# A change to a kernel

A Trainium2 kernel in Tile. Each change is traced through the code before it is run; then its result is given, and at the end why.

## The inputs

From the reference program:

~~~python
D_MODEL = 1024
BATCH = 1
SEQ = 2048
DEPTH = 1
CTX_LEN = 256
GRID_W = 64
W_CONV = D_MODEL
W_LRU = D_MODEL
LRU_BLOCKS = 8
LRU_BW = W_LRU // LRU_BLOCKS
CONV_A_WIDTH = 3
CONV_B_WIDTH = 4
LRU_C = 8.0
RMS_EPS = 1e-6
PROJ_WIDTHS = (W_CONV, W_CONV, W_CONV, W_CONV, W_LRU, W_LRU, D_MODEL, D_MODEL)
SPLIT_POINTS = tuple(int(v) for v in np.cumsum(PROJ_WIDTHS)[:-1])
D_IN = int(sum(PROJ_WIDTHS))
kernel_name = "hybrid_shortconv_rglru_dit_block"
_drawn_inputs = setup_inputs
def setup_inputs(seed: int = 0) -> dict:
    key = jax.random.key(seed)
    ks = jax.random.split(key, 20)
    f32 = jnp.float32
    nrm = lambda k, shape, s: jax.random.normal(k, shape, f32) * s
    x = nrm(ks[0], (BATCH, SEQ, D_MODEL), 1.0)
    c = nrm(ks[1], (BATCH, D_MODEL), 1.0)
    ctx = nrm(ks[2], (BATCH, CTX_LEN, D_MODEL), 1.0)
    c_ctx = nrm(ks[3], (D_MODEL,), 1.0)
    w_ada = nrm(ks[4], (DEPTH, D_MODEL, 3 * D_MODEL), D_MODEL ** -0.5)
    b_ada = nrm(ks[5], (DEPTH, 3 * D_MODEL), 0.02)
    norm_g = 1.0 + nrm(ks[6], (DEPTH, D_MODEL), 0.05)
    w_in = nrm(ks[7], (DEPTH, D_MODEL, D_IN), D_MODEL ** -0.5)
    conv3_w = nrm(ks[8], (DEPTH, CONV_A_WIDTH, W_CONV), CONV_A_WIDTH ** -0.5)
    conv4_w = nrm(ks[9], (DEPTH, CONV_B_WIDTH, W_LRU), CONV_B_WIDTH ** -0.5)
    conv4_b = nrm(ks[10], (DEPTH, W_LRU), 0.02)
    lru_wr = nrm(ks[11], (DEPTH, 2, LRU_BLOCKS, LRU_BW, LRU_BW), LRU_BW ** -0.5)
    lru_br = nrm(ks[12], (DEPTH, 2, W_LRU), 0.02)
    lru_wi = nrm(ks[13], (DEPTH, 2, LRU_BLOCKS, LRU_BW, LRU_BW), LRU_BW ** -0.5)
    lru_bi = nrm(ks[14], (DEPTH, 2, W_LRU), 0.02)
    a_pow = jax.random.uniform(ks[15], (DEPTH, 2, W_LRU), f32, 0.9, 0.999)
    base = a_pow ** (1.0 / LRU_C)
    lru_lambda = jnp.log(base) - jnp.log1p(-base)
    w_out_a = nrm(ks[16], (DEPTH, W_CONV, D_MODEL), W_CONV ** -0.5)
    w_out_b = nrm(ks[17], (DEPTH, W_LRU, D_MODEL), W_LRU ** -0.5)
    w_o = nrm(ks[18], (DEPTH, D_MODEL, D_MODEL), D_MODEL ** -0.5)
    final_g = 1.0 + nrm(ks[19], (D_MODEL,), 0.05)
    return {"x": x, "c": c, "ctx": ctx, "c_ctx": c_ctx, "w_ada": w_ada, "b_ada": b_ada,
            "norm_g": norm_g, "w_in": w_in, "conv3_w": conv3_w, "conv4_w": conv4_w,
            "conv4_b": conv4_b, "lru_wr": lru_wr, "lru_br": lru_br, "lru_wi": lru_wi,
            "lru_bi": lru_bi, "lru_lambda": lru_lambda, "w_out_a": w_out_a,
            "w_out_b": w_out_b, "w_o": w_o, "final_g": final_g}
def setup_inputs(seed=0):
    import zlib
    import numpy as np
    out = dict(_drawn_inputs(seed))
    spreads = {}
    factors = {'ctx': 10.762, 'lru_br': 26.868, 'lru_bi': 8.0}
    for name, (base, spread) in spreads.items():
        noise = np.random.default_rng([zlib.crc32(name.encode()), seed]).standard_normal(out[name].shape)
        drawn = base * np.exp(spread * noise) if base else spread * noise
        out[name] = __import__('jax').numpy.asarray(drawn.astype(out[name].dtype))
    for name, factor in factors.items():
        out[name] = (out[name] * factor).astype(out[name].dtype)
    return out
~~~

## The kernel

This version passes the check below.

~~~python
from contextlib import ExitStack
import concourse.bass as bass
import concourse.tile as tile
from concourse import mybir
from concourse._compat import with_exitstack
F32 = mybir.dt.float32
F32R = mybir.dt.float32r
AF = mybir.ActivationFunctionType
ALU = mybir.AluOpType
PSUM = bass.MemoryType.PSUM
P = 128
D = 1024
K = D // P
SEQ = 2048
CTX = 256
T = 512
NT = SEQ // T
ROW = 64
EPS = 1e-6
PARAMS = (("g", K), ("bada", 3 * K), ("w3", 3 * K), ("w4", 4 * K), ("b4", K), ("br", 2 * K),
          ("bi", 2 * K), ("lam", 2 * K), ("fg", K), ("c", K), ("cc", K))
NPAR = sum(n for _, n in PARAMS)
@with_exitstack
def trunk(ctx: ExitStack, tc: tile.TileContext, par, eye2, xT, ctxT, wada, wgate, crow, win, woa, wob, wo, lru, out):
    nc = tc.nc
    act, dve, pe = nc.scalar, nc.vector, nc.tensor
    A = act.activation
    def load(dst, src):
        nc.sync.dma_start(out=dst, in_=src)
    def stt(o, a, s, b, op0, op1, **kw):
        dve.scalar_tensor_tensor(o, a, s, b, op0=op0, op1=op1, **kw)
    M, AD, SU = ALU.mult, ALU.add, ALU.subtract
    ps = ctx.enter_context(tc.tile_pool(name="ps", bufs=6, space=PSUM))
    bd = ctx.enter_context(tc.tile_pool(name="bd", bufs=2, space=PSUM))
    cst = ctx.enter_context(tc.tile_pool(name="cst", bufs=1))
    big = ctx.enter_context(tc.tile_pool(name="big", bufs=4))
    wp = ctx.enter_context(tc.tile_pool(name="wp", bufs=2))
    def acc(name):
        return ps.tile([P, T], F32, tag="acc", name=name)
    h_dram = tc.dram_tile([2, P, K, T], F32, name="h_dram")
    pk_dram = tc.dram_tile([K, 2, P, 3, T], F32, name="pk_dram")
    yl_dram = tc.dram_tile([K, NT, P, T], F32, name="yl_dram")
    pa_dram = tc.dram_tile([K, NT, P, T], F32, name="pa_dram")
    ctx.enter_context(tc.manual_schedule())
    pr = cst.tile([P, NPAR], F32, name="pr")
    load(pr, par)
    eye = cst.tile([2, 2], F32, name="eye")
    load(eye, eye2)
    pv, o = {}, 0
    for nme, n in PARAMS:
        pv[nme] = pr[:, o:o + n]
        o += n
    def col(nme, j):
        return pv[nme][:, j:j + 1]
    ones = cst.tile([P, P], F32, name="ones")
    dve.memset(ones, 1.0)
    epsd = cst.tile([P, 1], F32, name="epsd")
    dve.memset(epsd, EPS)
    sc = cst.tile([P, K, 2], F32, name="sc")
    A(sc[:, :, 0], pv["c"], AF.Sigmoid)
    A(sc[:, :, 1], pv["cc"], AF.Sigmoid)
    dve.tensor_mul(sc[:, :, 0], sc[:, :, 0], pv["c"])
    dve.tensor_mul(sc[:, :, 1], sc[:, :, 1], pv["cc"])
    ns = cst.tile([P, 2 * K], F32, name="ns")
    hs = cst.tile([P, 2 * K], F32, name="hs")
    st = cst.tile([P, K, 2], F32, name="st")
    ab = cst.tile([P, 2, 2, K], F32, name="ab")
    gate = cst.tile([P, K], F32, name="gate")
    order = []
    for hf in range(2):
        for c in range(K):
            order += [win[4 * K + c], win[2 * K + c], win[c], win[K + c], win[3 * K + c]]
        order += [win[6 * K + d] for d in range(K)]
        order += [woa[d] for d in range(K)]
    for hf in range(2):
        order += [win[5 * K + c] for c in range(K)]
        order += [win[7 * K + d] for d in range(K)]
        order += [wob[d] for d in range(K)]
        order += [wo[d] for d in range(K)]
    raws, parts, special = {}, {}, {}
    def fetch(i):
        if i < len(order) and i not in raws:
            raws[i] = wp.tile([P, K, P], F32, tag="wr", name=f"wr{i}")
            load(raws[i], order[i])
    def split(i):
        if i >= len(order):
            return
        fetch(i)
        if i in special:
            hi, lo = special[i]()
        else:
            hi = wp.tile([P, K, P], F32R, tag="wh", name=f"wh{i}")
            lo = wp.tile([P, K, P], F32R, tag="wl", name=f"wl{i}")
        A(hi, raws[i], AF.Copy)
        dve.tensor_sub(lo, raws[i], hi)
        parts[i] = (hi, lo)
        fetch(i + 1)
    def gemm(dst, w, x, passes=(0, 1, 2), ks=range(K)):
        (wh, wl), (xh, xl) = w, x
        for j in passes:
            a, b = ((wh, xh), (wl, xh), (wh, xl))[j]
            for k in ks:
                pe.matmul(dst, a[:, k, :], b[:, k, :], start=j == 0 and k == 0, stop=j == 2 and k == K - 1)
    def unit(i, t, x, mid=None):
        a = acc(f"a{i}_{t}")
        if mid:
            gemm(a, parts[i], x[t], (0,))
            mid()
            gemm(a, parts[i], x[t], (1, 2))
        else:
            gemm(a, parts[i], x[t])
        return a
    def rsq(dst, ss, tmp):
        A(dst, ss, AF.Ln, bias=epsd, scale=1.0 / D)
        A(dst, dst, AF.Exp, scale=-0.5)
        stt(tmp, dst, -0.5 / D, dst, M, M)
        stt(tmp, ss, D * EPS, tmp, AD, M)
        stt(dst, tmp, 1.5, dst, AD, M)
    def bcast_sum(src):
        a = acc("ss")
        n = src.shape[-1]
        pe.matmul(a[:, :n], ones, src, start=True, stop=True)
        return a[:, :n]
    def pq(tag, name, dt=F32R):
        return big.tile([P, K, T], dt, tag=tag, name=name)
    def pair(tag, name):
        return [(pq(tag, f"{name}{t}h"), pq(tag, f"{name}{t}l")) for t in range(2)]
    lag = []
    def flush():
        while lag:
            lag.pop(0)()
    def put(dst, k, x):
        hi, lo = dst[0][:, k, :], dst[1][:, k, :]
        A(hi, x, AF.Copy)
        lag.append(lambda: dve.tensor_sub(lo, x, hi))
    def put_h(dst, k, x):
        hi, lo = dst[0][:, k, :], dst[1][:, k, :]
        b = ab[:, 0, 1, k:k + 1]
        A(hi, x, AF.Identity, bias=b)
        lag.append(lambda: stt(lo, x, b, hi, AD, SU))
    def mod(x, rs, k, v=0):
        stt(x, x, ab[:, v, 0, k:k + 1], rs, M, M)
    hT = pair("P", "hA")
    cxs = ExitStack()
    cx = cxs.enter_context(tc.tile_pool(name="cx", bufs=1))
    hc = cx.tile([P, K, CTX], F32, name="hc")
    xs = [pq("Q", f"xs{t}", F32) for t in range(2)]
    qt = pq("Q", "qt", F32)
    rss = [qt[:, 0, :], qt[:, 1, :], qt[:, 2, :CTX]]
    w23 = []
    def square(x, n, key, j):
        sq = qt[:, key:K:K - 1 - key, :n] if j == 0 else qt[:, 3 + 2 * (j % 2):5 + 2 * (j % 2), :n]
        A(sq, x[:, 2 * j:2 * j + 2, :], AF.Square)
        return sq
    def sums(x, n, key):
        s2 = square(x, n, key, 0)
        for j in range(1, K // 2):
            dve.tensor_add(s2, s2, square(x, n, key, j))
        dve.tensor_add(rss[key], rss[key], qt[:, K - 1, :n])
    def newton(key, n, b):
        tmp_, r = qt[:, K - 1, :n], rss[key]
        stt(tmp_, r, -0.5 / D, r, M, M)
        stt(tmp_, b, D * EPS, tmp_, AD, M)
        stt(r, tmp_, 1.5, r, AD, M)
    def hmod(t, *ks):
        for k in ks:
            mod(xs[t][:, k, :], rss[t], k)
    def hput(t, *ks):
        for k in ks:
            put_h(hT[t], k, xs[t][:, k, :])
    def los(n):
        for _ in range(n):
            lag.pop(0)()
    def rln(key, b):
        A(rss[key], b, AF.Ln, bias=epsd, scale=1.0 / D)
        A(rss[key], rss[key], AF.Exp, scale=-0.5)
    def hcmod(k):
        mod(hc[:, k, :], rss[2], k, 1)
        A(hc[:, k, :], hc[:, k, :], AF.Identity, bias=ab[:, 1, 1, k:k + 1])
    def wdest(j):
        def f():
            if not w23:
                w23.append(pq("Q", "w23"))
            return [w23[0][:, :, (2 * j + h) * P:(2 * j + h + 1) * P] for h in range(2)]
        return f
    def wdest4():
        w = pq("Q", "w4x")
        return w[:, :, 0:P], w[:, :, P:2 * P]
    special[2], special[3], special[4] = wdest(0), wdest(1), wdest4
    with tc.tile_pool(name="s0", bufs=1) as s0:
        wcs = {}
        def xload(t):
            for j in range(2):
                k = slice(j * K // 2, (j + 1) * K // 2)
                load(xs[t][:, k, :], xT[t, :, k, :])
        def wload(m, mid=None):
            wcs[m] = s0.tile([P, K, 4 * P], F32, tag="wc", name=f"wc{m}", bufs=2)
            for j in range(2):
                k = slice(j * K // 2, (j + 1) * K // 2)
                load(wcs[m][:, k, :], wada[m, :, k, :])
                if mid and j == 0:
                    xload(0)
        wload(0)
        wload(1, "x0")
        lam = pv["lam"]
        t0 = s0.tile([P, 2 * K], F32, name="t0")
        t1 = s0.tile([P, 2 * K], F32, name="t1")
        q = s0.tile([P, 2 * K], F32, name="q")
        stt(t0, lam, -1.0, lam, M, ALU.max)
        A(t0, t0, AF.Exp, scale=-1.0)
        dve.tensor_scalar(q, t0, 2.0, None, op0=AD)
        dve.reciprocal(q, q)
        dve.tensor_mul(q, q, t0)
        dve.tensor_mul(t0, q, q)
        dve.memset(t1, 1.0 / 19)
        for j in range(17, 0, -2):
            dve.tensor_mul(t1, t1, t0)
            dve.tensor_scalar(t1, t1, 1.0 / j, None, op0=AD)
        dve.tensor_mul(t1, t1, q)
        dve.tensor_scalar(q, lam, -1.0, 0.0, op0=M, op1=ALU.max)
        stt(t1, t1, 2.0, q, M, AD)
        dve.tensor_scalar(ns, t1, -8.0, None, op0=M)
        dve.tensor_scalar(hs, t1, 4.0, None, op0=M)
        rows = {}
        def matvec(m, ks=range(K)):
            if 0 in ks:
                rows[m] = acc(f"row{m}")[:2, :]
            for k in ks:
                pe.matmul(rows[m], sc[:, k, :], wcs[m][:, k, :], start=k == 0, stop=k == K - 1)
        def evac(m):
            r = rows[m]
            rows[m] = s0.tile([2, 4 * P], F32, tag="rows", name=f"rows{m}", bufs=2)
            A(rows[m], r, AF.Copy)
        def turn(m):
            mv = bd.tile([P, T], F32, tag="bd", name="mods")[:, :8].rearrange("p (a j v) -> p a j v", a=2, j=2)
            for a in range(2):
                for j in range(2):
                    q_ = (2 * a + j) * P
                    pe.matmul(mv[:, a, j, :], rows[m][:, q_:q_ + P], eye, start=True, stop=True)
            k = 2 * m
            for v in range(2):
                s_, b_ = ab[:, v, 0, k:k + 2], ab[:, v, 1, k:k + 2]
                dve.tensor_add(s_, mv[:, 0, :, v], pv["bada"][:, K + k:K + k + 2])
                dve.tensor_add(b_, mv[:, 1, :, v], pv["bada"][:, k:k + 2])
                stt(s_, s_, 1.0, pv["g"][:, k:k + 2], AD, M)
        matvec(0)
        wload(2)
        evac(0)
        sums(xs[0], T, 0)
        matvec(1, range(4))
        turn(0)
        matvec(1, range(4, 6))
        b0 = bcast_sum(rss[0])
        rln(0, b0)
        matvec(1, range(6, K))
        wload(3)
        fetch(0)
        fetch(1)
        load(hc, ctxT)
        xload(1)
        evac(1)
        newton(0, T, b0)
        matvec(2, range(5))
        turn(1)
        matvec(2, range(5, K))
        hmod(0, 0, 1)
        hput(0, 0, 1)
        hmod(0, 2, 3)
        evac(2)
        hput(0, 2, 3)
        los(4)
        matvec(3, range(4))
        turn(2)
        matvec(3, range(4, K))
        hmod(0, 4, 5)
        split(0)
        hput(0, 4, 5)
        los(2)
        split(1)
        evac(3)
        sums(hc, CTX, 2)
        aL, aG = acc("aL"), acc("aG")
        k6, k8 = range(6), range(6, K)
        def lg(p_, ks):
            for i, a in enumerate((aL, aG)):
                gemm(a, parts[i], hT[0], (p_,), ks)
        lg(0, k6)
        turn(3)
        hmod(0, 6, 7)
        hput(0, 6, 7)
        los(2)
    lg(1, k6)
    b2 = bcast_sum(rss[2])
    lg(0, k8)
    lg(1, k8)
    lg(2, range(K))
    for half in range(2):
        base = half * 7 * K
        ya = []
        with tc.tile_pool(name=f"lp{half}", bufs=1) as lp:
            def lt(tag, bufs=1, shape=(P, T), dt=F32):
                return lp.tile(list(shape), dt, tag=tag, name=tag, bufs=bufs)
            def scan(o, a, u, init):
                dve.tensor_tensor_scan(o, a, u, init, op0=M, op1=AD)
            wrs = {}
            def bd_fetch(c):
                if c < K:
                    wrs[c] = lt("br", 1, (P, 4, P))
                    load(wrs[c], lru[c])
            bd_fetch(0)
            late = []
            def step(c):
                S = {}
                i0 = base + 5 * c
                def bd_split():
                    S["bw"] = lt("bh", 1, (P, 4, P), F32R), lt("bl", 1, (P, 4, P), F32R)
                    A(S["bw"][0], wrs[c], AF.Copy)
                    dve.tensor_sub(S["bw"][1], wrs[c], S["bw"][0])
                    bd_fetch(c + 1)
                def conv4(a, xc, r):
                    A(xc, a, AF.Identity, scale=col("w4", 2 * K + c), bias=col("b4", c))
                    av = a.rearrange("p (g r) -> p g r", r=r)
                    xv = xc.rearrange("p (g r) -> p g r", r=r)
                    stt(xv[:, :, 2:], av[:, :, :r - 2], col("w4", c), xv[:, :, 2:], M, AD)
                    stt(xv[:, :, 1:], av[:, :, :r - 1], col("w4", K + c), xv[:, :, 1:], M, AD)
                    stt(xv[:, :, :r - 1], av[:, :, 1:], col("w4", 3 * K + c), xv[:, :, :r - 1], M, AD)
                def split_x(xc):
                    n = xc.shape[-1]
                    xh, xl = lt("xh", 1, dt=F32R)[:, :n], lt("xl", 1, dt=F32R)[:, :n]
                    A(xh, xc, AF.Copy)
                    dve.tensor_sub(xl, xc, xh)
                    S["x"] = (xh, xl)
                def alloc_gates(t, n=T):
                    pk = lt("pk", 2, (P, 3, T))
                    if n == T or c:
                        r = [lt(x) for x in ("rf", "if", "af", "rb")]
                    else:
                        r = [lt("sg", 2), lt("sg", 2), lt("af"), lt("cn", 2)]
                    S[t, 0] = [x[:, :n] for x in r[:3]]
                    S[t, 1] = [r[3][:, :n], pk[:, 1, :n], pk[:, 0, :n]]
                    S[t] = pk
                def bdmm(t, d, n=T):
                    (bh, bl), (xh, xl) = S["bw"], S["x"]
                    S["g"] = g = []
                    p_ = bd.tile([P, T], F32, tag="bd", name="bdp") if n < T else None
                    for j in range(2):
                        if n < T:
                            q_ = p_[:, j * n:(j + 1) * n]
                        else:
                            q_ = bd.tile([P, T], F32, tag="bd", name="bdp")
                        for m, (w, v) in enumerate(((bh, xh), (bl, xh), (bh, xl))):
                            pe.matmul(q_, w[:, 2 * d + j, :], v, start=m == 0, stop=m == 2)
                        g.append(q_)
                def sig(t, d):
                    for q_, dst, b in zip(S["g"], S[t, d], ("br", "bi")):
                        A(dst, q_, AF.Sigmoid, bias=col(b, d * K + c))
                def decay(t):
                    for d in range(2):
                        r, i, a = S[t, d]
                        A(a, r, AF.Exp, scale=ns[:, d * K + c:d * K + c + 1])
                        A(r, r, AF.Tanh, scale=hs[:, d * K + c:d * K + c + 1])
                    for d in range(2):
                        A(S[t, d][0], S[t, d][0], AF.Sqrt)
                def drive(t, xc, d):
                    r, i, a = S[t, d]
                    dve.tensor_mul(i, i, xc)
                    stt(r, a, 1.0, r, AD, M)
                    dve.tensor_mul(i, i, r)
                def cx_gemm(w=None):
                    a = acc("ac")[:, :CTX]
                    for k in range(K):
                        pe.matmul(a, (raws[i0] if w is None else w)[:, k, :], hc[:, k, :], start=k == 0, stop=k == K - 1)
                    S["xcc"] = lt("xc" if c else "gc", 2)[:, :CTX]
                    conv4(a, S["xcc"], CTX)
                    split_x(S["xcc"])
                def cx_bd():
                    alloc_gates("c", CTX)
                    for d in range(2):
                        bdmm("c", d, CTX)
                        sig("c", d)
                def cx_scan():
                    pk = S["c"]
                    drive("c", S["xcc"], 0)
                    r, i, a = S["c", 0]
                    scan(pk[:, 2, :CTX], a, i, 0.0)
                    dve.tensor_copy(st[:, c, 0:1], pk[:, 2, CTX - 1:CTX])
                    drive("c", S["xcc"], 1)
                    r, i, a = S["c", 1]
                    scan(i[:, ::-1], a[:, ::-1], i[:, ::-1], 0.0)
                    dve.tensor_copy(st[:, c, 1:2], i[:, 0:1])
                def conv_x(t, a):
                    S["xc", t] = lt("xc", 2)
                    conv4(a, S["xc", t], ROW)
                def gc(t, a):
                    S["gc", t] = lt("gc", 2)
                    A(S["gc", t], a, AF.Copy)
                def scans(t):
                    pk = S[t]
                    drive(t, S["xc", t], 0)
                    r, i, a = S[t, 0]
                    init = st[:, c, 0:1] if t == 0 else S[0][:, 2, T - 1:T]
                    scan(pk[:, 2, :], a, i, init)
                    drive(t, S["xc", t], 1)
                    if half == 0:
                        load(pk_dram[c, t], pk)
                    if t == 1:
                        dve.tensor_copy(st[:, c, 0:1], pk[:, 2, T - 1:T])
                        if half == 1:
                            for tt in (1, 0):
                                pk = S[tt]
                                init = st[:, c, 1:2] if tt else S[1][:, 1, 0:1]
                                scan(pk[:, 1, ::-1], pk[:, 0, ::-1], pk[:, 1, ::-1], init)
                                dve.tensor_add(pk[:, 2, :], pk[:, 2, :], pk[:, 1, :])
                                load(yl_dram[c, 2 + tt], pk[:, 2, :])
                            dve.tensor_copy(st[:, c, 1:2], S[0][:, 1, 0:1])
                def conv3(t, a):
                    cv = S["gc", t]
                    dve.tensor_mul(cv, a, cv)
                    y = S["y", t] = lt("cn", 2)
                    dve.tensor_scalar(y, cv, col("w3", K + c), None, op0=M)
                    cv_, yv = (z.rearrange("p (g r) -> p g r", r=ROW) for z in (cv, y))
                    stt(yv[:, :, 1:], cv_[:, :, :ROW - 1], col("w3", c), yv[:, :, 1:], M, AD)
                    stt(yv[:, :, :ROW - 1], cv_[:, :, 1:], col("w3", 2 * K + c), yv[:, :, :ROW - 1], M, AD)
                def gb(t, a):
                    dve.tensor_mul(S["y", t], S["y", t], a)
                def zs(t, a):
                    sg = S["sg", t] = lt("sg", 2)
                    A(sg, a, AF.Sigmoid)
                def zp(t, a):
                    sg = S["sg", t]
                    dve.tensor_mul(sg, sg, a)
                    dve.tensor_mul(S["y", t], S["y", t], sg)
                    flush()
                    if not ya:
                        ya.extend(pair("Q", f"ya{half}"))
                    put(ya[t], c, S["y", t])
                def za(t, a):
                    zs(t, a)
                    zp(t, a)
                if half == 0 and c == 0:
                    split(2)
                    w0 = lt("pk", 2, (P, 3, T))[:, :2, :].rearrange("p a (b n) -> p (a b) n", n=P)
                    load(w0, order[0])
                    sums(xs[1], T, 1)
                    split(3)
                    load(h_dram[0], xs[0])
                    conv_x(0, aL)
                    bd_split()
                    bs = []
                    aV = unit(2, 0, hT, lambda: bs.append(bcast_sum(rss[1])))
                    b1 = bs[0]
                    A(rss[2], b2, AF.Ln, bias=epsd, scale=1.0 / D)
                    A(rss[1], b1, AF.Ln, bias=epsd, scale=1.0 / D)
                    A(rss[1], rss[1], AF.Exp, scale=-0.5)
                    A(rss[2], rss[2], AF.Exp, scale=-0.5)
                    newton(1, T, b1)
                    newton(2, CTX, b2)
                    gc(0, aG)
                    hmod(1, 0, 1)
                    hput(1, 0, 1)
                    for k in range(K):
                        hcmod(k)
                    split(4)
                    aB = unit(3, 0, hT)
                    cx_gemm(w0)
                    hmod(1, 2, 3, 4, 5, 6, 7)
                    hput(1, 2, 3, 4, 5, 6, 7)
                    aZ = unit(4, 0, hT)
                    cx_bd()
                    flush()
                    split_x(S["xc", 0])
                    load(h_dram[1], xs[1])
                    a = unit(0, 1, hT)
                    alloc_gates(0)
                    bdmm(0, 0)
                    decay("c")
                    conv3(0, aV)
                    gb(0, aB)
                    conv_x(1, a)
                    sig(0, 0)
                    split(5)
                    cx_scan()
                    a = unit(1, 1, hT)
                    bdmm(0, 1)
                    sig(0, 1)
                    split_x(S["xc", 1])
                    split(6)
                    decay(0)
                    gc(1, a)
                    a = unit(2, 1, hT)
                    alloc_gates(1)
                    bdmm(1, 0)
                    sig(1, 0)
                    scans(0)
                    conv3(1, a)
                    a = unit(3, 1, hT)
                    bdmm(1, 1)
                    sig(1, 1)
                    zs(0, aZ)
                    decay(1)
                    gb(1, a)
                    zp(0, aZ)
                    a = unit(4, 1, hT)
                    late.extend((lambda: scans(1), lambda: za(1, a)))
                    return
                if half == 0:
                    cx_gemm()
                bd_split()
                if late:
                    late.pop(0)()
                a = unit(i0, 0, hT)
                if half == 0:
                    cx_bd()
                if late:
                    late.pop(0)()
                conv_x(0, a)
                if half == 0:
                    decay("c")
                    cx_scan()
                split_x(S["xc", 0])
                flush()
                a = unit(i0, 1, hT)
                split(i0 + 2)
                conv_x(1, a)
                a = unit(i0 + 1, 0, hT)
                gc(0, a)
                alloc_gates(0)
                bdmm(0, 0)
                sig(0, 0)
                a = unit(i0 + 1, 1, hT)
                bdmm(0, 1)
                split(i0 + 3)
                gc(1, a)
                sig(0, 1)
                split_x(S["xc", 1])
                decay(0)
                a = unit(i0 + 2, 0, hT)
                conv3(0, a)
                scans(0)
                a = unit(i0 + 2, 1, hT)
                alloc_gates(1)
                bdmm(1, 0)
                split(i0 + 4)
                sig(1, 0)
                conv3(1, a)
                a = unit(i0 + 3, 0, hT)
                bdmm(1, 1)
                sig(1, 1)
                decay(1)
                gb(0, a)
                a = unit(i0 + 3, 1, hT)
                split(i0 + 5)
                gb(1, a)
                scans(1)
                a = unit(i0 + 4, 0, hT)
                za(0, a)
                a = unit(i0 + 4, 1, hT)
                split(i0 + 6)
                za(1, a)
            for c in range(K):
                step(c)
            flush()
        if half == 0:
            cxs.close()
        with tc.tile_pool(name=f"op{half}", bufs=1) as op:
            sgs, rst, xps = {}, {}, {}
            def xfetch(n):
                if half == 0 and n < 16:
                    xps[n] = op.tile([P, 2, T], F32, tag="xp", name=f"xp{n}", bufs=3)
                    load(xps[n], xT[2 + n % 8 // 4, :, 2 * (n % 4):2 * (n % 4) + 2, :])
            xfetch(0)
            xfetch(1)
            i0 = base + 5 * K
            for n in range(2 * K):
                d, t = n // 2, n % 2
                a = unit(i0 + d, t, hT)
                if t:
                    split(i0 + d + 2)
                s = sgs[d, t] = op.tile([P, T], F32, tag="sm", name="sm", bufs=16)
                A(s, a, AF.Sigmoid)
                if half == 0 and n < 8:
                    tt, x = 2 + n // 4, xps.pop(n)
                    if n % 4 == 0:
                        rst[tt] = op.tile([P, T], F32, tag=f"ss{tt}", name=f"ss{tt}")
                    for j in range(2):
                        if n % 4 == 0 and j == 0:
                            A(rst[tt], x[:, 0, :], AF.Square)
                        else:
                            A(x[:, j, :], x[:, j, :], AF.Square)
                            dve.tensor_add(rst[tt], rst[tt], x[:, j, :])
                    xfetch(n + 2)
                if half == 0 and n in (8, 10):
                    tt = 2 + (n - 8) // 2
                    rsq(rst[tt], bcast_sum(rst[tt]), op.tile([P, T], F32, tag="tm", name="tm2"))
            if half == 0:
                hN = pair("P", "hB")
            i0 = base + 6 * K
            for n in range(2 * K):
                d, t = n // 2, n % 2
                a = unit(i0 + d, t, ya)
                if t:
                    split(i0 + d + 2)
                s = sgs[d, t]
                dve.tensor_mul(s, s, a)
                load(pa_dram[d, 2 * half + t], s)
                if half == 0 and n < 8:
                    x, tt = xps.pop(8 + n), n // 4
                    for j in range(2):
                        k = 2 * (n % 4) + j
                        mod(x[:, j, :], rst[2 + tt], k)
                        put_h(hN[tt], k, x[:, j, :])
                    flush()
                    xfetch(n + 10)
        if half == 0:
            hT = hN
    bp = ctx.enter_context(tc.tile_pool(name="bp", bufs=1))
    tail = []
    def w4(name):
        return bp.tile([P, 2, T], F32, tag="w4", name=name, bufs=8)
    def tmp(name):
        return bp.tile([P, T], F32, tag="tp", name=name, bufs=7)
    LAST = ((1, 0, T), (0, 0, T // 2), (0, T // 2, T // 2))
    lds, ldq = [], []
    for half in (1, 0):
        h2 = slice(2 * half, 2 * half + 2)
        lds += [yl_dram[d, h2].rearrange("t p n -> p t n") for d in range(K)]
        lds += [pa_dram[d, h2].rearrange("t p n -> p t n") for d in range(K)]
        if half == 1:
            lds += [xT[h2, :, d, :].rearrange("t p n -> p t n") for d in range(K)]
        else:
            lds += [xT[t, :, 2 * j:2 * j + 2, n:n + m] for t, n, m in LAST for j in range(4)]
    def ld_fetch():
        if lds:
            src = lds.pop(0)
            x = bp.tile([P, 2, T], F32, tag="ld", name="ld", bufs=2)[:, :, :src.shape[-1]]
            load(x, src)
            ldq.append(x)
    def ld():
        x = ldq.pop(0)
        ld_fetch()
        return x
    def norm_out(zt, ss, n, dsts):
        rsq(ss, bcast_sum(ss), tmp("tm3")[:, :n])
        out_jobs = []
        for d in range(K):
            def job(d=d):
                z = zt(d)
                stt(z, z, col("fg", d), ss, M, M)
                if dsts(d):
                    load(*dsts(d))
            out_jobs.append(job)
        return out_jobs
    for half in (1, 0):
        base = 14 * K + (1 - half) * 4 * K
        yb = pair("Q" if half else "P", f"yb{half}")
        if half == 1:
            ld_fetch()
            cb = w4("cb")
            cv = cb.rearrange("p t n -> p (t n)")
            sb = w4("sb")
            sv = sb.rearrange("p t n -> p (t n)")
            load(cv, crow.broadcast_to([P, D]))
            A(sv, cv, AF.Sigmoid)
            dve.tensor_mul(cv, cv, sv)
        for c in range(K):
            if half == 1:
                wg = w4("wg").rearrange("p t n -> p (t n)")
                load(wg, wgate[c])
            yl = ld()
            for t in range(2):
                a = unit(base + c, t, hT)
                if t:
                    split(base + c + 2)
                flush()
                s = tmp("sz")
                A(s, a, AF.Sigmoid)
                dve.tensor_mul(s, s, a)
                dve.tensor_mul(s, s, yl[:, t, :])
                put(yb[t], c, s)
                if half == 1 and t == 0:
                    stt(wg, wg, 1.0, cv, M, M, accum_out=gate[:, c:c + 1])
                if tail:
                    tail.pop(0)()
        flush()
        while tail:
            tail.pop(0)()
        if half == 1:
            dve.tensor_add(gate, gate, pv["bada"][:, 2 * K:])
        sgs, pks = {}, {}
        def pk_fetch(n):
            if half == 1 and n < 2 * K:
                pks[n] = [tmp("pk") for _ in range(3)]
                for j in range(3):
                    load(pks[n][j], pk_dram[n // 2, 1 - n % 2, :, j, :])
        pk_fetch(0)
        i0 = base + K
        for n in range(2 * K):
            d, t = n // 2, n % 2
            if t == 0:
                sgs[d] = w4("smb")
            a = unit(i0 + d, t, hT)
            if t:
                split(i0 + d + 2)
            A(sgs[d][:, t, :], a, AF.Sigmoid)
            if half == 1:
                pk_fetch(n + 1)
                ab_, ub, hf = pks.pop(n)
                dve.tensor_tensor_scan(ub[:, ::-1], ab_[:, ::-1], ub[:, ::-1], st[:, d, 1:2], op0=M, op1=AD)
                dve.tensor_copy(st[:, d, 1:2], ub[:, 0:1])
                dve.tensor_add(hf, hf, ub)
                load(yl_dram[d, 1 - t], hf)
        mg = pair("P" if half else "Q", f"mg{half}")
        i0 = base + 2 * K
        for d in range(K):
            pa = ld()
            for t in range(2):
                a = unit(i0 + d, t, yb)
                if t:
                    split(i0 + d + 2)
                flush()
                s = tmp("mgt")
                dve.tensor_mul(s, sgs[d][:, t, :], a)
                dve.tensor_add(s, s, pa[:, t, :])
                put(mg[t], d, s)
        flush()
        i0 = base + 3 * K
        zs = {}
        if half == 1:
            hT = pair("Q", "hC")
            hxs = {}
            def hx_fetch(n):
                if n < 2 * K:
                    hxs[n] = tmp("hx")
                    load(hxs[n], h_dram[n // K, :, n % K, :])
            ssq = [tmp(f"ssq{t}") for t in range(2)]
            hx_fetch(0)
            hx_fetch(1)
            for d in range(K):
                xt = ld()
                z = zs[d] = w4("z")
                for t in range(2):
                    n = 2 * d + t
                    a = unit(i0 + d, t, mg)
                    if t:
                        split(i0 + d + 2)
                    stt(z[:, t, :], a, gate[:, d:d + 1], xt[:, t, :], M, AD)
                    flush()
                    hx = hxs.pop(n)
                    put_h(hT[n // K], n % K, hx)
                    hx_fetch(n + 2)
                    if d == 0:
                        A(ssq[t], z[:, t, :], AF.Square)
                    else:
                        s = tmp("sqt")
                        A(s, z[:, t, :], AF.Square)
                        dve.tensor_add(ssq[t], ssq[t], s)
            flush()
            def start(t, zs=zs, ssq=ssq):
                tail.extend(norm_out(
                    lambda d: zs[d][:, t, :], ssq[t], T,
                    lambda d: (out[d, :, (2 + t) * T:(3 + t) * T], zs[d][:, t, :])))
            tail.append(lambda: (start(0), start(1)))
        else:
            for j in range(K):
                def dest(j=j):
                    if "w" not in zs:
                        zs["w"] = [pq("P", f"wo{n}") for n in range(4)]
                    q_ = slice((j % 4) * P, (j % 4 + 1) * P)
                    return [zs["w"][2 * h + j // 4][:, :, q_] for h in range(2)]
                if j >= 2:
                    special[i0 + j] = dest
            for t, n0, n in LAST:
                ss = tmp("ss")[:, :n]
                sl = slice(n0, n0 + n)
                for d in range(K):
                    if d % 2 == 0:
                        xt = ld()
                        if n0 == 0:
                            zs[t, d // 2] = w4("z")
                    z = zs[t, d // 2][:, d % 2, sl]
                    a = acc("ao")[:, :n]
                    gemm(a, parts[i0 + d], [v[:, :, sl] for v in mg[t]])
                    if t:
                        split(i0 + d + 2)
                    stt(z, a, gate[:, d:d + 1], xt[:, d % 2, :], M, AD)
                    if d == 0:
                        A(ss, z, AF.Square)
                    else:
                        s = tmp("sqt")[:, :n]
                        A(s, z, AF.Square)
                        dve.tensor_add(ss, ss, s)
                    if tail:
                        tail.pop(0)()
                def begin(t=t, n0=n0, n=n, ss=ss, sl=sl):
                    tail.extend(norm_out(
                        lambda d: zs[t, d // 2][:, d % 2, sl], ss, n,
                        lambda d: d % 2 and (
                            out[d - 1:d + 1, :, t * T + n0:t * T + n0 + n].rearrange("d p n -> p d n"),
                            zs[t, d // 2][:, :, sl])))
                tail.append(begin)
            while tail:
                tail.pop(0)()
def kernel(**inputs):
    import numpy as _np
    import concourse.bacc as _bacc
    import concourse.tile as _tile
    from concourse import mybir as _mybir
    from concourse.bass_utils import run_bass_kernel_spmd as _run
    g = {k: _np.asarray(v) for k, v in inputs.items()}
    def cols(v):
        return v.reshape(-1, P).T
    def blocks(w):
        return w.reshape(K, P, -1, P).transpose(2, 1, 0, 3)
    par = _np.concatenate([cols(v) for v in (
        g["norm_g"], g["b_ada"], g["conv3_w"], g["conv4_w"], g["conv4_b"], g["lru_br"], g["lru_bi"],
        g["lru_lambda"], g["final_g"], g["c"], g["c_ctx"])], axis=1)
    wa = g["w_ada"][0]
    ss = wa[:, :2 * D].reshape(K, P, 2, 4, 2 * P)[:, :, ::-1].transpose(3, 1, 0, 2, 4).reshape(4, P, K, 4 * P)
    lw = _np.stack([g["lru_wr"][0], g["lru_wi"][0]], axis=1)
    feed = {
        "par": par,
        "eye2": _np.eye(2, dtype=_np.float32),
        "xT": g["x"][0].reshape(NT, T, K, P).transpose(0, 3, 2, 1),
        "ctxT": g["ctx"][0].reshape(CTX, K, P).transpose(2, 1, 0),
        "wada": ss,
        "wgate": wa[:, 2 * D:].T.reshape(K, P, D),
        "crow": g["c"].reshape(1, D),
        "win": blocks(g["w_in"][0]),
        "woa": blocks(g["w_out_a"][0]),
        "wob": blocks(g["w_out_b"][0]),
        "wo": blocks(g["w_o"][0]),
        "lru": lw.transpose(2, 3, 0, 1, 4).reshape(K, P, 4, P),
    }
    feed = {k: _np.ascontiguousarray(v) for k, v in feed.items()}
    nc = _bacc.Bacc("TRN2", target_bir_lowering=False, num_devices=1)
    args = [nc.dram_tensor(k, v.shape, _mybir.dt.from_np(v.dtype), kind="ExternalInput").ap()
            for k, v in feed.items()]
    o = nc.dram_tensor("outT", (K, P, SEQ), F32, kind="ExternalOutput").ap()
    with _tile.TileContext(nc) as tc:
        trunk(tc, *args, o)
    r = _run(nc, [feed], core_ids=[0])
    y = r.results[0]["outT"]
    return _np.ascontiguousarray(y.reshape(D, SEQ).T).reshape(1, SEQ, D)
~~~

## The check

Each version is built for the chip and then run in the instruction-level simulator with its race detector on. The run must end, and the outputs must be finite and agree with the reference within bounds. A version can fail by a data race, a semaphore race, a deadlock, NaN or inf, wrong values, a read of memory that it has not written, or a refusal by the build. The simulator fills memory that was never written with NaN and refuses most reads of bytes that still belong to an earlier tile. Tile gives a tile its slot at its first write; tiles of one tag take their slots in the order in which the code first writes them, while other ready work may be reordered; a deadlock over slots is found when the kernel is built.

## Change 1, to the kernel above

~~~diff
--- before.py
+++ after.py
@@ -82,7 +82,10 @@
         if i < len(order) and i not in raws:
             raws[i] = wp.tile([P, K, P], F32, tag="wr", name=f"wr{i}")
             load(raws[i], order[i])
-    def split(i):
+    def split_lo(i):
+        hi, lo = parts[i]
+        dve.tensor_sub(lo, raws[i], hi)
+    def split(i, now=True):
         if i >= len(order):
             return
         fetch(i)
@@ -92,8 +95,9 @@
             hi = wp.tile([P, K, P], F32R, tag="wh", name=f"wh{i}")
             lo = wp.tile([P, K, P], F32R, tag="wl", name=f"wl{i}")
         A(hi, raws[i], AF.Copy)
-        dve.tensor_sub(lo, raws[i], hi)
         parts[i] = (hi, lo)
+        if now:
+            split_lo(i)
         fetch(i + 1)
     def gemm(dst, w, x, passes=(0, 1, 2), ks=range(K)):
         (wh, wl), (xh, xl) = w, x
@@ -189,8 +193,8 @@
     special[2], special[3], special[4] = wdest(0), wdest(1), wdest4
     with tc.tile_pool(name="s0", bufs=1) as s0:
         wcs = {}
-        def xload(t):
-            for j in range(2):
+        def xload(t, *js):
+            for j in js:
                 k = slice(j * K // 2, (j + 1) * K // 2)
                 load(xs[t][:, k, :], xT[t, :, k, :])
         def wload(m, mid=None):
@@ -198,8 +202,8 @@
             for j in range(2):
                 k = slice(j * K // 2, (j + 1) * K // 2)
                 load(wcs[m][:, k, :], wada[m, :, k, :])
-                if mid and j == 0:
-                    xload(0)
+                if mid:
+                    xload(0, j)
         wload(0)
         wload(1, "x0")
         lam = pv["lam"]
@@ -257,14 +261,14 @@
         fetch(0)
         fetch(1)
         load(hc, ctxT)
-        xload(1)
+        xload(1, 0, 1)
         evac(1)
         newton(0, T, b0)
+        hmod(0, 0, 1)
+        hput(0, 0, 1)
         matvec(2, range(5))
         turn(1)
         matvec(2, range(5, K))
-        hmod(0, 0, 1)
-        hput(0, 0, 1)
         hmod(0, 2, 3)
         evac(2)
         hput(0, 2, 3)
@@ -291,9 +295,10 @@
         los(2)
     lg(1, k6)
     b2 = bcast_sum(rss[2])
+    lg(2, k6)
     lg(0, k8)
     lg(1, k8)
-    lg(2, range(K))
+    lg(2, k8)
     for half in range(2):
         base = half * 7 * K
         ya = []
@@ -446,9 +451,12 @@
                     load(h_dram[0], xs[0])
                     conv_x(0, aL)
                     bd_split()
-                    bs = []
-                    aV = unit(2, 0, hT, lambda: bs.append(bcast_sum(rss[1])))
-                    b1 = bs[0]
+                    aV = acc("aV")
+                    gemm(aV, parts[2], hT[0], (0,))
+                    gemm(aV, parts[2], hT[0], (1,), range(5))
+                    b1 = bcast_sum(rss[1])
+                    gemm(aV, parts[2], hT[0], (1,), range(5, K))
+                    gemm(aV, parts[2], hT[0], (2,))
                     A(rss[2], b2, AF.Ln, bias=epsd, scale=1.0 / D)
                     A(rss[1], b1, AF.Ln, bias=epsd, scale=1.0 / D)
                     A(rss[1], rss[1], AF.Exp, scale=-0.5)
@@ -460,11 +468,15 @@
                     hput(1, 0, 1)
                     for k in range(K):
                         hcmod(k)
-                    split(4)
+                    split(4, False)
+                    hmod(1, 2, 3, 4)
+                    hput(1, 2)
                     aB = unit(3, 0, hT)
                     cx_gemm(w0)
-                    hmod(1, 2, 3, 4, 5, 6, 7)
-                    hput(1, 2, 3, 4, 5, 6, 7)
+                    split_lo(4)
+                    hput(1, 3, 4)
+                    hmod(1, 5, 6, 7)
+                    hput(1, 5, 6, 7)
                     aZ = unit(4, 0, hT)
                     cx_bd()
                     flush()
@@ -501,7 +513,7 @@
                     gb(1, a)
                     zp(0, aZ)
                     a = unit(4, 1, hT)
-                    late.extend((lambda: scans(1), lambda: za(1, a)))
+                    late.extend((lambda: scans(1), lambda: zs(1, a), lambda: zp(1, a)))
                     return
                 if half == 0:
                     cx_gemm()
@@ -518,6 +530,8 @@
                     decay("c")
                     cx_scan()
                 split_x(S["xc", 0])
+                if late:
+                    late.pop(0)()
                 flush()
                 a = unit(i0, 1, hT)
                 split(i0 + 2)
~~~

### Trace

**Step 1. The hunks.**
- `split` / `split_lo`: the low half may be computed later. Touches `raws` (tag `wr`, 2 slots), `wh`, `wl` and the `special` tiles in tags `Q` and `P`.
- `xload(t, *js)` and `wload`: the halves of `xs[0]` alternate with the halves of `wcs[1]` on the sync queue.
- `xload(1, 0, 1)`, with `hmod(0, 0, 1)` and `hput(0, 0, 1)` moved ahead of `matvec(2, range(5))`. Touches `xs[0]`, `hT[0]`, `ab`, `lag`.
- `lg(2, k6)` pulled ahead of `lg(0, k8)`. Touches PSUM `aL`, `aG`.
- `aV` built by hand, with `b1` inside pass 1. Tag `acc`, 6 slots.
- `split(4, False)`, `split_lo(4)`, and new groupings of `hmod(1, ..)` / `hput(1, ..)`.
- `late` has three entries, with a third pop after `split_x`. Touches tags `sg`, `cn`, `Q`, `acc`.

**Step 2. `split`, default path.** With `now=True` the order is `A(hi..)`, `parts[i] = (hi, lo)`, `split_lo(i)`, `fetch(i + 1)`. `split_lo` unpacks `parts[i]` after it is set, so each ordinary call emits its old instructions in their old order. For `i >= len(order)` it returns before either.

**Step 3. `xload`.** There are two callers. `wload(1, "x0")` gives j=0: `wcs[1][0:4]`, `xs[0][0:4]`; j=1: `wcs[1][4:8]`, `xs[0][4:8]`. `xload(1, 0, 1)` covers k 0..3 and 4..7 of `xs[1]`. Is any half missing? No: both tiles are filled before their first `square`. The other `wload` calls have `mid=None`. `xs[0]` is still first in `Q`, then `xs[1]` (or `qt`); neither needs a released slot among four.

**Step 4. Early `hmod(0, 0, 1)`.** It reads `ab[:, 0, 0, 0:2]`, `rss[0]` and `xs[0]`. Are the `ab` columns there? `turn(0)` has `k = 0` and writes columns 0:2 for both v and both s_, b_; it stands before `matvec(1, range(4, 6))`. `rss[0]` is finished by `newton(0, T, b0)` on the line above. `hput(0, 0, 1)` uses `ab[:, 0, 1, 0:2]`, also from `turn(0)`. Chunks 2 and 3 need `turn(1)`, which still precedes `hmod(0, 2, 3)`.
`lag` holds 2 entries, then 4 after `hput(0, 2, 3)`; `los(4)` empties it exactly. The remaining pairs are 4,5 with `los(2)` and 6,7 with `los(2)`. All eight low chunks are written, and no pop hits an empty list.

**Step 5. `lg` order.** `start` is true only at j=0, k=0, in `lg(0, k6)`. `stop` is true only at j=2, k=7, now in `lg(2, k8)`, the last call. Pairs issued: (0,k6), (1,k6), (2,k6), (0,k8), (1,k8), (2,k8): all 24 products once. `lg(2, k6)` reads `hT[0]` low chunks 0..5, written by `los(4)` and `los(2)`.
Could `bcast_sum(rss[2])`, with its own `start=True`, clear the bits of `aL`? The Trainium skill's PSUM page says a first matmul clears its bank's bits in the written quadrants. But `b2` is another `acc` tile, padded to its own bank, and `aL` and `aG` are still live, so the clear stays away from them.

**Step 6. `aV`.** Pass 0 is k 0..7 with start at k=0; pass 1 is k 0..4, then `b1`, then k 5..7; pass 2 has stop at k=7. That is 24 products. `parts[2]` was completed by `split(2)`. `rss[1]` comes from `sums(xs[1], T, 1)`, which is earlier. Allocation order remains `aL, aG, b2, aV, b1`. For the next ones (`aB`, `ac`, `aZ`, `a0_1`), `aL` was consumed by `conv_x`, `b2` and `b1` by `newton`, and `aG` by `gc(0, aG)`; with 6 slots nothing waits on a later reader.

**Step 7. `split(4, False)`.** `special[4]` gives `w4x`, the fifth `Q` tile after `xs[0]`, `xs[1]`, `qt`, `w23`. Its first write needs a release: `xs[0]`'s last reader is `load(h_dram[0], xs[0])`, already issued, and its lag entries are gone by Step 4.
`fetch(5)` now precedes the read of `raws[4]` by `split_lo(4)`. Does it overwrite `raws[4]`? Two `wr` slots hold 3 and 4; tile 5 takes the slot of 3, whose two reads ended in `split(3)`. Tile 6 is fetched in `split(5)`, after `split_lo(4)`. So `raws[4]` survives.
Who reads `parts[4]` low? `unit(4, 0, hT)`, issued after `split_lo(4)`. `unit(3, 0, hT)` and `cx_gemm(w0)` use `parts[3]` and `w0`.
Can the deferred DVE subtract close a cycle? It follows `conv4` of `cx_gemm` on DVE, which waits for matmuls on `hc` and `w0`; neither waits for `w4x` low. No cycle.

**Step 8. `hmod` / `hput` on t=1.** hmod: 0,1; 2,3,4; 5,6,7. hput: 0,1; 2; 3,4; 5,6,7. Each chunk occurs once, and each put follows its mod. All eight low subtracts wait for `flush()` after `cx_bd()`, before `load(h_dram[1], xs[1])` and before `unit(0, 1, hT)`. `ab` is complete after `turn(3)`, and `rss[1]` after `newton(1, T, b1)`. The `P` tag has four tiles for four slots.

**Step 9. `late`.** Step 0 returns, so its `a` stays `unit(4, 1)`. Step 1 pops `scans(1)` after `bd_split`, `zs(1, a)` after `cx_bd`, and `zp(1, a)` after `split_x`: three entries, three pops, none left for step 2. Half 1 makes a fresh list.
- `sg`: step 0 uses two for the context gates (read out by `cx_scan`), the third in `zs(0)`, the fourth in `zs(1)`. With c=1, `alloc_gates("c", CTX)` takes `rf, if, af, rb`, so no `sg` appears between `zs` and `zp`.
- `cn`: `y1` is held longer; the next `cn` write is `conv3(0, a)` in step 1, after `zp` and the `flush()` that runs its lag subtract. `y0`'s lag subtract runs in `zp`'s own flush.
- `acc`: the late `a` lives across `ac` and `a5_0`: three of six.
- `xc`: `scans(1)` still precedes step 1's writes.
- `Q`: `ya[0]` hi and lo can take the slots of `xs[1]` and `qt`. `ya[1]` takes those of `w23` and `w4x`, last read by `unit(3, 1)` and `unit(4, 1)`, both issued earlier. `ya[0]` low is first written in `zp`'s flush, before `put(ya[1], 0, ..)`, so the order of first writes stands.

**Step 10. Intervening writes.** Between `zs` and `zp`, `conv_x`, `decay("c")`, `cx_scan` and `split_x` write `xc`, the gates, `pk`, `st`, `xh` and `xl`. None is read by `zp`, which reads `sg`, `y1` and the PSUM `a`. `st[:, 0]` was settled by `scans(1)`, and `cx_scan` of step 1 writes `st[:, 1]`. No new operand kind or engine enters, and no tile grows.

**Step 11. Weighing.** No fault was found. The riskiest new access is the late read of `raws[4]` and late write of `w4x` low; `split_lo(4)`, standing before both `unit(4, 0, hT)` and `split(5)`, closes it. Next is the longer-held `y1` and `a`, closed by the third pop before `flush()`. Product sums change only in rounding order. The forecast is that the version passes.

Verdict before the run: it passes the check (chance of passing: 95 in 100).

### Result

The version passed the check.

## Why change 1 passed

A near version deadlocked:

~~~text
DeadlockException: Deadlock detected!
Tile cn_1161 (needed by I-1162, InstTensorScalarPtr from kernel.py::425) is waiting for a slot of tag 'cn' (without tag= or offset=, a tile's tag is its name) of pool 'lp0' (bufs=2); all of that tag's slots are held by cn_1102, cn_753.
If the tiles on a line above must be live at the same time, raise bufs= for their tag or give some of them another tag.
  line 853, in kernel: with _tile.TileContext(nc) as tc:
~~~

From that version to this one:

~~~diff
--- before.py
+++ after.py
@@ -194,6 +194,6 @@
     with tc.tile_pool(name="s0", bufs=1) as s0:
         wcs = {}
-        def xload(t):
-            for j in range(2):
+        def xload(t, *js):
+            for j in js:
                 k = slice(j * K // 2, (j + 1) * K // 2)
                 load(xs[t][:, k, :], xT[t, :, k, :])
@@ -203,6 +203,6 @@
                 k = slice(j * K // 2, (j + 1) * K // 2)
                 load(wcs[m][:, k, :], wada[m, :, k, :])
-                if mid and j == 0:
-                    xload(0)
+                if mid:
+                    xload(0, j)
         wload(0)
         wload(1, "x0")
@@ -262,12 +262,12 @@
         fetch(1)
         load(hc, ctxT)
-        xload(1)
+        xload(1, 0, 1)
         evac(1)
         newton(0, T, b0)
+        hmod(0, 0, 1)
+        hput(0, 0, 1)
         matvec(2, range(5))
         turn(1)
         matvec(2, range(5, K))
-        hmod(0, 0, 1)
-        hput(0, 0, 1)
         hmod(0, 2, 3)
         evac(2)
@@ -531,7 +531,7 @@
                     cx_scan()
                 split_x(S["xc", 0])
-                flush()
                 if late:
                     late.pop(0)()
+                flush()
                 a = unit(i0, 1, hT)
                 split(i0 + 2)
~~~

The tight place is tag `cn`, with 2 slots. `zp(1, a)` ends in `put(ya[t], c, S["y", t])`, which queues a subtract that still reads step 0's `y1`.

In this version step 1 pops `zp` and then calls `flush()`, so that subtract is issued before either `conv3` of step 1. `y0`'s subtract is issued by the flush inside `zp`. Both slots can then be released.

The near version called `flush()` first and popped `zp` afterwards. The subtract stayed in `lag` until the flush inside `za(0, a)`, which the code reaches only after `conv3(0, a)` and `conv3(1, a)`. The first new `y` takes `y0`'s slot; the second needs `y1`'s, whose last reader comes later in the DVE order under `manual_schedule`. The message shows a `cn` tile waiting in a `TensorScalarPtr` instruction, with both slots held. Likely `cn_753` is step 0's `y1`, `cn_1102` the `y` of `conv3(0, a)` and `cn_1161` that of `conv3(1, a)`; the message does not name them so.

The deciding rule, that a slot is freed only after its tile's last access (here a read), comes from the code's order and the message.

On a chip. No chip run of this version is shown, and a pass in the simulator leaves that open.

The trace in hindsight. The forecast was right. Step 9 decided it: it names the longer-held `y1` and closes it with "`zp` and the `flush()` that runs its lag subtract", the very order the near version breaks. One item of step 9 is false: "`scans(1)` still precedes step 1's writes" of `xc`. With c=1, `cx_gemm()` stands before the first pop and writes `S["xcc"]` from tag `xc`. It can take the slot of `S["xc", 0]`, last read in `scans(0)`, so no harm follows. The pass settles the build-time slot doubts over `Q`, `acc`, `sg` and `cn`. No step rested on left-out lines.

To carry over. When a deferred step that itself queues a later read is moved near a flush, check that the flush comes after it and before the code's next tiles of the tag being read need that slot.
